# A change to a kernel

A Trainium2 kernel in raw Bass. Each change is traced through the code before it is run; then its result is given, and at the end why.

## The inputs

From the reference program:

~~~python
D_MODEL = 1024
BATCH = 1
SEQ = 256
DEPTH = 2
CHUNK = 64
N_A_LAYERS = DEPTH // 2
N_B_LAYERS = DEPTH - N_A_LAYERS
MIX_WIDTH = D_MODEL
MEM_TOKENS = 256
MEM_HEADS = 4
MEM_WIDTH = D_MODEL // 4
MEM_HEAD_DIM = MEM_WIDTH // MEM_HEADS
A_WIDTH = MIX_WIDTH - MEM_WIDTH
A_HEADS = 4
A_HEAD_DIM = A_WIDTH // A_HEADS
A_CONV = 4
B_HEAD_DIM = 64
B_HEADS = A_WIDTH // B_HEAD_DIM
B_WIDTH = B_HEADS * B_HEAD_DIM
BAND_CHUNKS = 9
BAND = BAND_CHUNKS * CHUNK
KV_PAD = BAND - CHUNK
MAX_REL = 128
REL_SIZE = MAX_REL + CHUNK
D_FF = ((8 * D_MODEL // 3 + 127) // 128) * 128
FFN_CONV = 3
A_IN = 4 * A_WIDTH + 2 * A_HEADS + MEM_WIDTH
B_IN = B_WIDTH + MEM_WIDTH
EPS = 1e-6
GRID_W = 64
CTX_LEN = 256
NA_HEADS = 8
NA_HEAD_DIM = 64
NA_WIDTH = NA_HEADS * NA_HEAD_DIM
NA_KH = 8
NA_KW = 16
HG_HEADS = 4
HG_KEY_DIM = 128
HG_VAL_DIM = 128
HG_KEY = HG_HEADS * HG_KEY_DIM
HG_VAL = HG_HEADS * HG_VAL_DIM
HG_CHUNK = 32
D_FF_2 = 2816
CONV_W = 3
N_EVEN = (DEPTH + 1) // 2
N_ODD = DEPTH // 2
def setup_inputs(seed=0):
    out = dict(first_inputs(seed))
    for name, value in second_inputs(seed + 1).items():
        if name != "x":
            out[name + "_2"] = value
    return out
def setup_inputs(seed=0):
    import zlib
    import numpy as np
    out = dict(_drawn_inputs(seed))
    spreads = {}
    factors = {'a_conv_b': 6.293,
     'ffn_conv_b': 3.687,
     'norm_mix_w_2': 4.556,
     'norm_ffn_w_2': 5.873,
     'na_rpb_2': 8.0,
     'hg_lb_logits_2': 8.0,
     'hg_norm_w_2': 8.0,
     'od_conv_b_2': 64.0,
     'ffn_conv_b_2': 8.0,
     'final_norm_w_2': 8.228}
    for name, (base, spread) in spreads.items():
        noise = np.random.default_rng([zlib.crc32(name.encode()), seed]).standard_normal(out[name].shape)
        drawn = base * np.exp(spread * noise) if base else spread * noise
        out[name] = __import__('jax').numpy.asarray(drawn.astype(out[name].dtype))
    for name, factor in factors.items():
        out[name] = (out[name] * factor).astype(out[name].dtype)
    return out
~~~

## The kernel

This version passes the check below. Parts that the changes do not touch are left out, as marked.

~~~python
import concourse.bass as bass
from concourse import mybir
from contextlib import ExitStack
FP = mybir.dt.float32
FR = mybir.dt.float32r
U32 = mybir.dt.uint32
ACT = mybir.ActivationFunctionType
ALU = mybir.AluOpType
AXX = mybir.AxisListType.X
P = 128
D = 1024
KB = D // P
# ... lines 13 to 20 left out
HGH = 4
CH = 32
NCH = T // CH
B_BESIDE = """kv_v0 kv_v0 b_q0 b_q0 ada kv_k1 kv_k1 ada kv_v1 kv_v1 ada b_q1 b_q1 ada kv_k2 kv_k2 ada kv_v2 kv_v2 ada
              b_q2 b_q2 ada ada ada ada ada ada ada ada ada ada""".split()
A_BESIDE = "a_v0 a_v0 a_v1 a_v1 a_v2 a_v2 a_qk0 a_qk0 a_qk1 a_qk1".split()
def beside(order, prefix):
    out = []
    for n, name in enumerate(order):
        if name == "ada":
            out.append((f"{prefix}{order[:n].count(name)}", 1, "ada", None))
        elif name not in order[:n]:
            kind = "tm" if name[:-1] in ("kv_v", "a_v") else "fm"
            out.append((name, 1, kind, "lat2" if name.startswith("b_q") else "lat"))
    return out
STREAM = [
    ("mk0", 1, "fm", "ctx"), ("mv0", 1, "tm", "ctx"),
    ("a_qm", 1, "fm", "lat"), *beside(A_BESIDE, None), ("a_qk", 4, "fm", "lat"), ("a_o", 3, "fm", "lat"),
# ... lines 39 to 45 stand in the diff
    ("e_hi1", 1, "tm2", "both"), ("ada_h3", 3, "ada", None),
    ("e_hg1", 1, "fm", "lat"), ("e_nk0", 1, "fm2", "both"), ("ada_h4", 6, "ada", None),
    ("e_nk1", 1, "fm2", "both"), ("ada_h5", 6, "ada", None),
    ("e_nq", 2, "fm", "lat"), ("e_nv", 2, "tm2", "both"),
    ("e_out", 4, "fm", "mix"), ("ffn2", 3 * NI, "ffn", "lat"),
    ("o_b", 4, "fm", "lat"), ("o_cu", 8, "fm", "lat"), ("o_out", 4, "fm", "mix"), ("ffn3", 3 * NI, "ffn", "lat"),
]
class Job:
    def __init__(self, unit, kind, half, src, number, banked):
        self.unit, self.kind, self.half, self.src = unit, kind, half, src
        self.number, self.banked = number, banked
def plan():
    jobs, unit, number, banked, last, ada, seen, split = {}, 0, 0, 0, [], {}, 0, [0]
    for name, units, kind, src in STREAM:
        out = []
        if kind == "ada":
            ada[name] = seen
            seen += units
        for u in range(units):
            for half in range(2 if kind.endswith("2") else 1):
                fills = kind != "ada" and not (kind == "ffn" and ffn_kind(u) == "down")
                out.append(Job(unit + u, kind, half, src, number, banked if fills else None))
                number += kind != "ada"
                banked += fills
            last.append(number)
            split.append(split[-1] + (kind != "ada"))
        jobs[name] = out
        unit += units
    return jobs, unit, last, ada, split
# ... lines 75 to 78 left out
JOBS, NU, LAST, ADA, SPLIT = plan()
MODS = [(n, j) for n in ADA for j in JOBS[n]]
ADA_UNITS = {j.unit for _, j in MODS}
# ... lines 82 to 84 left out
H_BESIDE = [JOBS["e_ff1"], JOBS["e_hg0"] + JOBS["e_hq1"], JOBS["e_fb1"], JOBS["e_hi1"],
            [JOBS["e_hg1"][0], JOBS["e_nk0"][0]], [JOBS["e_nk0"][1]], [JOBS["e_nk1"][0]], [JOBS["e_nk1"][1]]]
H_ADA = ADA["ada_h0"]
def pieces_beside(order, prefix):
    out = {}
    for n, name in enumerate(order):
        if name == "ada":
            out[n] = ("ada", f"{prefix}{order[:n].count(name)}")
# ... lines 93 to 98 left out
for _n, _w in [("mix_g", 16), ("ffn_g", 16), ("kv_g", 8), ("fin_g", 8), ("mix_w2", 16), ("ffn_w2", 16),
               ("fin_w2", 8), ("a_conv", 60), ("a_head", 6), ("ffn_conv", 4 * NI * 8), ("od_conv", 32),
               ("ada_b", 96), ("hg_lb", 16), ("hg_w", 4), ("cc", 16), ("gate_b", 8)]:
# ... lines 102 to 111 left out
def build(nc, io, out):
    JN = JOBS
    with ExitStack() as ctx:
# ... lines 115 to 133 left out
        lb = sb("lb", [P, 4, 2, HGH])
# ... lines 135 to 140 left out
        arena = sb("arena", [P, arena_floats])
# ... lines 142 to 193 left out
        hv = area(4096, 4, 512)
# ... lines 195 to 205 left out
        nv = hv
# ... lines 207 to 214 left out
        def vc(name, c=0, n=1):
            at = VECS[name][0] + c
            return vec[:, at:at + n]
# ... lines 218 to 256 left out
        job_done, job_evac = sem("job_done"), sem("job_evac")
        out_done = sem("out_done")
        dve_step, act_step = sem("dve_step"), sem("act_step")
        R = {n: sem(n) for n in (
# ... lines 261 to 266 left out
            "lb_in", "lb_exp", "hg_fg", "hg_g", "hg_b", "hg_bd", "hg_e", "hg_kd", "hg_vb", "hg_att", "hg_kdt",
# ... lines 268 to 276 left out
        def stored(name):
            return JOBS[name][-1].banked + 1
# ... lines 279 to 325 left out
        def _(act):
            A = nc.scalar
            made, stats, applied, copied = [0], [0], [0], [0]
            def hi(v):
# ... lines 330 to 332 left out
                A.activation(whi[v % RING][:], raw[v % RING][:], ACT.Copy).then_inc(unit_hi, 1)
            def rows_out():
                name, j = MODS[copied[0]]
                act.wait_ge(*used(j.unit))
                if copied[0]:
                    act.wait_ge(R["ada_turned"], copied[0])
                A.activation(ada_row[:], m_rows, ACT.Copy).then_inc(R["ada_out"], 1)
                copied[0] += 1
            def upto(v):
                while made[0] <= min(v, NU - 1):
                    if made[0] not in ADA_UNITS:
                        hi(made[0])
                    made[0] += 1
            def jobs(name, after=None):
                for n, j in enumerate(JOBS[name]):
                    upto(j.unit + 2)
                    if after:
                        act.wait_ge(job_evac, j.banked + 1)
                        after(n, j)
            def square(src, i):
                A.activation(sq[:, 2 * i:2 * i + 2, :], src[:, 2 * i:2 * i + 2, :], ACT.Square) \
                    .then_inc(R["sq_done"], 1)
            def root():
                stats[0] += 1
                act.wait_ge(R["rv_done"], stats[0])
                A.activation(rs[:], var[:], ACT.Sqrt).then_inc(R["rs_done"], 1)
# ... lines 359 to 363 left out
            def apply(shift=None, col=0, before=None):
# ... lines 365 to 368 left out
                for k in range(KB):
                    act.wait_ge(R["t_done"], base + k + 1)
                    dst = h_hi[:, k, col:col + T]
                    if shift is None:
                        A.activation(dst, t[:, k, :], ACT.Copy).then_inc(R["h_hi_done"], 1)
                    else:
                        A.activation(dst, t[:, k, :], ACT.Identity, bias=shift(k)).then_inc(R["h_hi_done"], 1)
            def ffn_parts(n):
                return lambda i: (R["x_ready"], 4 * n + i + 1)
            def attention(tl, t0, g0, banks, beside={}, after={}):
                n = len(tl)
                SB_, PT_, OB = banks
                for i in range(n + 5):
                    if i < n:
# ... lines 383 to 386 left out
                        A.activation(a["p"][g % 3][:, 0:a["w"]], SB_[g % len(SB_)][:, 0:a["w"]], ACT.Exp,
                                     bias=small[g % 3][:, 0:1], accum_out=small[g % 3][:, 1:2]) \
                            .then_inc(R["at_exp"], 1)
                    if 0 <= i - 2 < n:
# ... lines 391 to 394 left out
                        A.activation(a["t"][g % 2][:, 0:a["w"]], PT_[g % len(PT_)][:, 0:a["w"]], ACT.Copy) \
                            .then_inc(R["at_pt"], 1)
                    if i >= 4 and (i - 4) % 4 == 3:
                        gg = (i - 4) // 4
                        act.wait_ge(R["at_o"], t0 + i - 3)
                        A.activation(mix_hi[:, tl[i - 4]["mix"], :], OB[(g0 + gg) % 2], ACT.Copy) \
                            .then_inc(R["mix_hi_done"], 1)
                    kind, j = beside.get(i, (None, None))
                    if kind == "ada":
                        rows_out()
                    elif kind == 0:
                        upto(j.unit + 2)
                    kind, j = beside.get(i - 2, (None, None))
                    if kind == 1 and j in after:
                        act.wait_ge(job_evac, j.banked + 1)
                        after[j]()
            def ffn(name, f, func):
                j0, u0, b0 = JOBS[name][0].number, JOBS[name][0].unit, JOBS[name][0].banked
                def wh(r, i):
# ... lines 414 to 416 left out
                    A.activation(whi[s][:], raw[s][:], ACT.Copy).then_inc(unit_hi, 1)
                def gate(i):
                    act.wait_ge(job_evac, i * 2 + (b0 + 1))
                    A.activation(f_s, f_y, func).then_inc(R["ffn_act"], 1)
                def hidden(i, down):
                    act.wait_ge(job_evac, i * 2 + (b0 + 2))
                    if down is not None:
                        act.wait_ge(job_done, down)
                    A.activation(hd_hi[:], f_h, ACT.Copy).then_inc(R["hdh_done"], 1)
# ... lines 426 to 454 left out
            A.activation(h_hi[:, :, T:512], t[:], ACT.Copy).then_inc(R["ctx_hi"], 1)
# ... lines 456 to 460 left out
            A.activation(sc[:].rearrange("p k n -> p (k n)"), vc("cc", 0, 16), ACT.Silu).then_inc(R["cc_ready"], 1)
# ... lines 462 to 465 left out
            def q_silu(n, j):
                dst = (aq if n < 3 else ak)[:, 2 * (n % 3):2 * (n % 3) + 2, :]
                A.activation(dst, m_y[n % 2], ACT.Silu).then_inc(R["q_silu"], 1)
            def o_sig(n, j):
                dst = ao[:, 2 * n:2 * n + 2, :]
                A.activation(dst, dst, ACT.Sigmoid).then_inc(R["o_sig"], 1)
# ... lines 472 to 474 left out
            A.activation(g_row[0:4, 2, :], g_row[0:4, 2, :], ACT.Exp).then_inc(R["gate_e"], 1)
            act.wait_ge(R["gate_e"], 1)
            A.activation(g_row[0:4, 2, :], g_row[0:4, 2, :], ACT.Ln, bias=1.0).then_inc(R["gate_l"], 1)
            jobs("a_qk", lambda n, j: q_silu(n + 2, j))
            act.wait_ge(R["row_ready"], 1)
            A.activation(g_row[0:4, 5, :], g_row[0:4, 5, :], ACT.Exp, scale=-1.0).then_inc(R["em_exp"], 1)
            def output_gate(n):
                j = JOBS["a_o"][n]
                act.wait_ge(job_evac, j.banked + 1)
                o_sig(n, j)
            upto(JOBS["a_o"][0].unit + 2)
            output_gate(0)
            for h in range(MH + 1):
                if h < MH:
# ... lines 489 to 491 left out
                    A.activation(m_e, m_arg, ACT.Exp).then_inc(R["ml_e"], 1)
                if h == 0:
                    upto(JOBS["a_o"][2].unit)
                    output_gate(1)
                if h:
# ... lines 497 to 500 left out
                    A.activation(m_sq[:, 0, :], Dn[2][:, 0:T], ACT.Square).then_inc(R["ml_sq"], 1)
                    A.activation(m_sq[pr:pr + 64, 1, :], Dn[2][pr:pr + 64, T:512], ACT.Square) \
                        .then_inc(R["ml_sq"], 1)
                    rows_out()
                    if h == MH:
                        upto(JOBS["mk1"][0].unit)
                    rows_out()
                if h == 2:
                    output_gate(2)
            upto(JOBS["mv1"][0].unit)
            act.wait_ge(R["ml_rv"], MH)
            A.activation(m_v, m_v, ACT.Sqrt).then_inc(R["ml_rs"], 1)
            for i in range(2):
                act.wait_ge(R["ml_h"], 4 * i + 4)
                A.activation(mix_hi[:, 3 * i:3 * i + 3, :], m_hm[:, 3 * i:3 * i + 3, :], ACT.Copy) \
                    .then_inc(R["mix_hi_done"], 1)
            jobs("mk1")
            jobs("mv1")
            jobs("a_out", lambda n, j: square(x, n))
            root()
            apply()
            ffn("ffn0", 0, ACT.Silu)
            stat(x, ffn_parts(0))
            apply(before=finished("ffn0"))
# ... lines 525 to 530 stand in the diff
            root()
            apply()
            ffn("ffn1", 1, ACT.Silu)
            stat(x, ffn_parts(1))
            applied[0] += 1
            stat(ctxx, lambda i: (ld["ctx"], 16))
            act.wait_ge(R["mod_ready"], 1)
            apply(lambda k: mod[:, 0, k, 1:2], T)
            stat(x, lambda i: (R["t_done"], KB * 5 + 2 * i + 2))
            apply(lambda k: mod[:, 0, k, 0:1])
            def f_sig(d, h):
                A.activation(hf[d][:, h, :], hf[d][:, h, :], ACT.Sigmoid).then_inc(R["hgf_sig"], 1)
            def silu(a):
                A.activation(a, a, ACT.Silu).then_inc(R["hgq_silu"], 1)
            def of(name, half=0):
# ... lines 546 to 555 stand in the diff
                    act.wait_ge(R["hg_fg"], e + 1)
                    A.activation(s_b[s], s_fg[s], ACT.Ln).then_inc(R["hg_g"], 1)
                if 0 < e <= 2 * HGH:
                    if e > 1:
                        rows_out()
                    act.wait_ge(R["hg_att"], e)
                    A.activation(s_kt.rearrange("p a b -> p (a b)"), Dn[1][:], ACT.Copy).then_inc(R["hg_kdt"], 1)
                    rows_out()
                if e < 2 * HGH:
                    act.wait_ge(R["hg_b"], e + 1)
                    if e > 1:
                        act.wait_ge(R["hg_o"], e - 1)
                    A.activation(s_q[s], s_b[s][:, 0:T], ACT.Exp).then_inc(R["hg_e"], 1)
                    A.activation(s_k[s], s_b[s][:, 0:T], ACT.Exp, scale=-1.0).then_inc(R["hg_e"], 1)
                    ends = s_b[s][:, CH - 1:T:CH] if s == 0 else s_b[s][:, 0:T:CH]
                    A.activation(s_dec[s][:], ends, ACT.Exp).then_inc(R["hg_e"], 1)
                    act.wait_ge(R["hg_bd"], e + 1)
                    A.activation(s_bd[s], s_bd[s], ACT.Exp).then_inc(R["hg_e"], 1)
                if 0 < e <= 2 * HGH:
                    rows_out()
                if e == 2 * HGH:
                    upto(JOBS["e_nq"][0].unit + 1)
                if e < 2 * HGH:
                    upto(H_BESIDE[e][-1].unit)
# ... lines 580 to 595 left out
                if e >= 2 and e % 2 == 0:
                    h = e // 2 - 1
                    act.wait_ge(R["hg_o"], e)
                    A.activation(hf[1][:, h, 0:T], N0[:, 0:T], ACT.Copy).then_inc(R["hg_sq"], 1)
                    A.activation(hf[0][:, h, 0:T], N0[:, 0:T], ACT.Square).then_inc(R["hg_sq"], 1)
                if e >= 3 and e % 2 == 1:
                    h = (e - 3) // 2
                    act.wait_ge(R["hg_rv"], h + 1)
                    A.activation(rs[:], var[:], ACT.Sqrt).then_inc(R["hg_rs"], 1)
                    act.wait_ge(R["hg_h"], h + 1)
                    A.activation(mix_hi[:, 4 + h, :], hf[0][:, h, T:512], ACT.Copy).then_inc(R["mix_hi_done"], 1)
# ... lines 607 to 618 left out
            def o_round(n, j):
                if n % 2:
                    act.wait_ge(R["od_h"], n // 2 + 1)
                    A.activation(mix_hi[:, n - 1:n + 1, :], ocv, ACT.Copy).then_inc(R["mix_hi_done"], 1)
# ... lines 623 to 629 left out
        def _(dve):
            V = nc.vector
            steps, made, stats, applied, rounded = [0], [0], [0], [0], [0]
            def step(ins):
                ins.then_inc(dve_step, 1)
                steps[0] = steps[0] + 1
            def sync():
                dve.wait_ge(dve_step, steps[0])
            def lo(v):
                dve.wait_ge(unit_hi, SPLIT[v] + 1)
                V.tensor_tensor(wlo[v % RING][:], raw[v % RING][:], whi[v % RING][:].bitcast(FP), ALU.subtract) \
                    .then_inc(raw_used[v % RING], 1)
            def upto(v):
                while made[0] <= min(v, NU - 1):
                    if made[0] not in ADA_UNITS:
                        lo(made[0])
                    made[0] += 1
            def bank(j):
                return L[j.banked % 2]
            def jobs(name, evac, after={}):
                for n, j in enumerate(JOBS[name]):
                    upto(j.unit + 2)
                    dve.wait_ge(job_done, j.number + 1)
                    evac(n, j, bank(j)).then_inc(job_evac, 1)
                    if n in after:
                        after[n]()
            def pair(ap):
                return ap.rearrange("p (a b) -> p a b", b=T)
            def stat(dim=D):
                dve.wait_ge(R["ss_done"], stats[0] + 1)
                stats[0] += 1
                step(V.tensor_scalar(var[:], N0[:, 0:T], 1.0 / dim, EPS, ALU.mult, ALU.add))
                sync()
                V.reciprocal(var[:], var[:]).then_inc(R["rv_done"], 1)
            def apply(g, src=None, dst=None, shift=None, col=0, before=None, to_h=True):
# ... lines 665 to 669 left out
                for k in range(KB + 1):
# ... lines 671 to 673 left out
                    if to_h and k:
# ... lines 675 to 677 left out
                        if shift is None:
                            V.tensor_tensor(a, t[:, q, :], b, ALU.subtract).then_inc(R["h_lo_done"], 1)
                        else:
                            V.scalar_tensor_tensor(a, t[:, q, :], shift(q), b, ALU.add, ALU.subtract) \
# ... lines 682 to 685 left out
            def conv(y, src, taps, bias, offsets):
                for n, (w, o) in enumerate(zip(taps, offsets)):
                    for c in range(2):
                        if n == 0:
                            ins = V.tensor_scalar(y[:, c, :], src[:, c, :], w(c), bias(c), ALU.mult, ALU.add)
                        else:
                            a, b = (0, T - o) if o > 0 else (-o, T)
                            d = y[:, c, o:T] if o > 0 else y[:, c, 0:T + o]
                            ins = V.scalar_tensor_tensor(d, src[:, c, a:b], w(c), d, ALU.mult, ALU.add)
# ... lines 695 to 698 left out
            def attention(tl, t0, g0, mixbase, banks, beside={}, evac=None, after={}):
                n = len(tl)
                SB_, PT_, OB = banks
                for i in range(n + 4):
# ... lines 703 to 707 left out
                    if 0 <= i - 1 < n:
                        a, g = tl[i - 1], t0 + i - 1
                        dve.wait_ge(R["at_exp"], g + 1)
                        step(V.reciprocal(small[g % 3][:, 2:3], small[g % 3][:, 1:2]))
# ... lines 712 to 714 left out
                    if i >= 4 and (i - 4) % 4 == 3:
# ... lines 716 to 718 left out
                        V.tensor_tensor(mix_lo[:, m, :], OB[(g0 + gg) % 2], mix_hi[:, m, :].bitcast(FP),
                                        ALU.subtract).then_inc(R["mix_lo_done"], 1)
                    kind, j = beside.get(i - 1, (None, None))
                    if kind == 0:
                        upto(j.unit + 2)
                    elif kind == 1:
                        dve.wait_ge(job_done, j.number + 1)
                        evac[j](bank(j)).then_inc(job_evac, 1)
                    if i in after:
                        after[i]()
            def residual(name, gate=None):
                def evac(n, j, b):
                    if gate is None:
                        dst = x[:, 2 * n:2 * n + 2, :]
                        return V.tensor_tensor(dst, dst, pair(b[:]), ALU.add)
                    d = [x[:, 2 * n + c, :] for c in range(2)]
                    step(V.scalar_tensor_tensor(d[0], b[:, 0:T], gate(2 * n), d[0], ALU.mult, ALU.add))
                    return V.scalar_tensor_tensor(d[1], b[:, T:512], gate(2 * n + 1), d[1], ALU.mult, ALU.add)
                jobs(name, evac)
            def ffn(name, f, offsets, gate=None):
                j0, u0, b0 = JOBS[name][0].number, JOBS[name][0].unit, JOBS[name][0].banked
                at = VECS["ffn_conv"][0] + 8 * NI * f
                g_bank, u_bank = L[b0 % 2], L[(b0 + 1) % 2]
                def wl(r, i):
                    s = (u0 + r) % RING
                    dve.wait_ge(unit_hi, i * 3 + (SPLIT[u0] + r + 1))
                    V.tensor_tensor(wlo[s][:], raw[s][:], whi[s][:].bitcast(FP), ALU.subtract).then_inc(raw_used[s], 1)
# ... lines 746 to 750 left out
                def convolve(i, g_job):
                    dve.wait_ge(job_done, g_job + 1)
                    conv(f_y, pair(g_bank[:]), [tap(i, n) for n in range(3)], tap(i, 3), offsets) \
                        .then_inc(job_evac, 1)
                def multiply(i, u_job):
                    dve.wait_ge(job_done, u_job + 1)
                    dve.wait_ge(R["ffn_act"], i + (f * NI + 1))
                    V.tensor_tensor(f_h, f_s, pair(u_bank[:]), ALU.mult).then_inc(job_evac, 1)
                def hidden(i):
                    dve.wait_ge(R["hdh_done"], i + (f * NI + 1))
                    V.tensor_tensor(hd_lo[:], f_h, hd_hi[:].bitcast(FP), ALU.subtract).then_inc(R["hdl_done"], 1)
# ... lines 762 to 792 left out
                for n in range(4):
# ... lines 794 to 797 left out
                    if gate is None:
                        dst = x[:, 2 * n:2 * n + 2, :]
                        V.tensor_tensor(dst, dst, pair(Dn[n][:]), ALU.add).then_inc(R["x_ready"], 1)
                    else:
                        for c in range(2):
                            dst = x[:, 2 * n + c, :]
                            ins = V.scalar_tensor_tensor(dst, Dn[n][:, c * T:c * T + T], gate(2 * n + c), dst,
                                                         ALU.mult, ALU.add)
# ... lines 806 to 811 left out
            V.tensor_tensor(h_lo[:, :, T:512], t[:], h_hi[:, :, T:512].bitcast(FP), ALU.subtract) \
# ... lines 813 to 818 left out
            apply(lambda k: vc("mix_g", k))
            jobs("mv0", to_mkv(0, 1))
            def qk_conv(n, j, b):
# ... lines 822 to 824 left out
                return conv(m_y[n % 2], pair(b[:]),
# ... lines 826 to 828 left out
            def gate_bias():
                dve.wait_ge(R["gate_tm"], 1)
                V.tensor_tensor(g_tm, M0[:, 0:16].rearrange("p (a b) -> p a b", b=8),
                                vc("gate_b", 0, 8).unsqueeze(1).to_broadcast([P, 2, 8]), ALU.add) \
# ... lines 833 to 839 left out
            def gate_scans():
                dve.wait_ge(R["gate_l"], 1)
                sync()
                step(V.tensor_tensor(g4[1], g4[1], g4[2], ALU.subtract))
                sync()
                step(V.tensor_tensor_scan(g4[3], ones[0:4, 0:1].to_broadcast([4, T]), g4[1], 0.0, ALU.mult, ALU.add))
                sync()
                step(V.tensor_tensor(g4[0], g4[0], g4[3], ALU.subtract))
# ... lines 848 to 850 left out
                step(V.tensor_tensor(g4[5], g4[3], g4[4], ALU.add))
# ... lines 852 to 862 left out
            jobs("a_qm", lambda n, j, b: V.tensor_scalar(qm, pair(b[:]), 0.125, None, ALU.mult))
            stores = {JOBS[f"a_v{n}"][0]: (lambda b, n=n: V.tensor_copy(av[:, :, 256 * n:256 * n + 256], pair(b[:])))
# ... lines 865 to 870 left out
            def output_gate(n):
                j = JOBS["a_o"][n]
                dve.wait_ge(job_done, j.number + 1)
                V.tensor_copy(ao[:, 2 * n:2 * n + 2, :], pair(bank(j)[:])).then_inc(job_evac, 1)
            upto(JOBS["a_o"][2].unit)
            output_gate(0)
            def weight_logs(h):
                dve.wait_ge(R["ml_s"], h + 1)
                step(V.tensor_copy(m_em[h % 2], Dn[1][:, T:512]))
                step(V.tensor_scalar(m_arg[:, 0:T], Dn[1][:, 0:T], g_col[:, 0, h:h + 1], 0.0, ALU.add, ALU.min))
                V.tensor_scalar(m_arg[:, T:T + P], Dn[1][:, P:T], g_col[:, 1, h:h + 1], 0.0, ALU.add, ALU.min) \
# ... lines 882 to 886 left out
            def numerator(h):
# ... lines 888 to 898 left out
                step(V.scalar_tensor_tensor(ao[:, full, :], Dn[2][:, 0:T], vc("a_head", full), ao[:, full, :],
                                            ALU.mult, ALU.mult))
                step(V.scalar_tensor_tensor(ao[hp, half, :], Dn[2][hp, T:512], vc("a_head", half)[hp],
                                            ao[hp, half, :], ALU.mult, ALU.mult))
            def variance(h):
                dve.wait_ge(R["ml_ss"], h + 1)
                sync()
                V.scalar_tensor_tensor(m_v[:, h, :], N0[:, 0:T], 1.0 / MD, m_d2, ALU.mult, ALU.add) \
# ... lines 907 to 910 left out
                V.reciprocal(m_v[:, h, :], m_v[:, h, :]).then_inc(R["ml_rv"], 1)
# ... lines 912 to 923 left out
            upto(JOBS["mk1"][0].unit)
# ... lines 925 to 930 left out
            upto(JOBS["mv1"][0].unit)
            for i in range(2):
# ... lines 933 to 935 left out
                V.tensor_tensor(mix_lo[:, b3, :], m_hm[:, b3, :], mix_hi[:, b3, :].bitcast(FP), ALU.subtract) \
# ... lines 937 to 941 left out
            apply(lambda k: vc("ffn_g", k))
            ffn("ffn0", 0, CAUSAL3)
            stat()
            apply(lambda k: vc("kv_g", k), before=finished("ffn0"))
            apply(lambda k: vc("mix_g", KB + k), col=T)
            def store_k(n):
                return lambda b: V.tensor_copy(bk[:, 2 * n:2 * n + 2, :], pair(b[:]))
            def store_v(n):
                return lambda b: V.tensor_copy(bv[:, :, 256 * n:256 * n + 256], pair(b[:]))
            def store_q(n):
                return lambda b: V.tensor_scalar(bq[:, 2 * n:2 * n + 2, :], pair(b[:]), 0.125, None, ALU.mult)
            jobs("kv_k0", lambda n, j, b: store_k(0)(b))
            jobs("b_qm", lambda n, j, b: V.tensor_scalar(bqm, pair(b[:]), 0.125, None, ALU.mult))
            def mask_band():
                dve.wait_ge(ld["band"], 16 * 2 * BH)
                V.memset(band[64:128, :, 64:128], NEG).then_inc(R["bias_ready"], 1)
                V.memset(band[64:128, :, P + 192:P + 256], NEG).then_inc(R["bias_ready"], 1)
            stores = {}
            for n in range(3):
                if n:
# ... lines 962 to 973 stand in the diff
                step(V.tensor_tensor(mod[:, layer, :, :], m_cols[:, 48 * layer:48 * layer + 48, :], bias, ALU.add))
                sync()
                for n, (slot, blk, c, name, at) in enumerate(gains):
                    ins = V.scalar_tensor_tensor(gain[:, slot, :], mod[:, layer, blk:blk + KB, c], 1.0,
                                                 vc(name, at, KB), ALU.add, ALU.mult)
                    if n == len(gains) - 1:
                        ins.then_inc(R["mod_ready"], 1)
                    else:
                        step(ins)
                dve.wait_ge(R["mod_ready"], layer + 1)
            stat()
            apply(lambda k: vc("fin_g", k), dst=x, to_h=False)
            modulation(0, [(0, 8, 1, "mix_w2", 0), (1, 8, 0, "mix_w2", 0), (2, 32, 0, "ffn_w2", 0)])
            stat()
            apply(lambda k: gain[:, 0, k:k + 1], src=ctxx, shift=lambda k: mod[:, 0, k, 1:2], col=T)
            stat()
            dve.wait_ge(R["h_lo_done"], rounded[0])
# ... lines 991 to 1011 stand in the diff
            dve.wait_ge(ld["hcons"], 16)
            chunk_mask = [cn("m_f"), cn("m_b")]
            resets = [cn("scan_f"), cn("scan_b")]
            def values(h):
                if h == 2:
                    dve.wait_ge(job_evac, JOBS["e_hi1"][0].banked + 1)
                for tb in range(2):
                    for c in range(4):
                        V.tensor_scalar(s_vb[:, tb, c * P:c * P + P], hv[:, tb, h * P:h * P + P],
                                        cn("row4")[:, c:c + 1], None, ALU.mult).then_inc(R["hg_vb"], 1)
            def forget(e):
                h, d = e // 2, e % 2
                dve.wait_ge(R["hgf_sig"], 4 * (h // 2) + 2 * d + h % 2 + 1)
                V.tensor_scalar(s_fg[d], hf[d][:, h, :], lb[:, 3, d, h:h + 1], lb[:, 2, d, h:h + 1],
                                ALU.mult, ALU.add).then_inc(R["hg_fg"], 1)
# ... lines 1027 to 1032 left out
            def decays(e):
                d = e % 2
                dve.wait_ge(R["hg_g"], e + 1)
                order = (lambda ap: ap[:, ::-1]) if d else (lambda ap: ap)
                V.tensor_tensor_scan(order(s_b[d]), order(resets[d]), order(s_b[d]), 0.0, ALU.mult, ALU.add) \
                    .then_inc(R["hg_b"], 1)
                step(V.tensor_scalar(s_fg[d], s_fg[d], -1.0, 1.0, ALU.mult, ALU.add))
                dve.wait_ge(R["hg_b"], e + 1)
                c3 = s_b[d][:, 0:T].rearrange("p (c n) -> p c n", n=CH)
                end = c3[:, :, 0:1] if d else c3[:, :, CH - 1:CH]
                cend = s_b[d][:, T:T + 1] if d else s_b[d][:, 511:512]
                step(V.tensor_tensor(s_bd[d][:, 0:T].rearrange("p (c n) -> p c n", n=CH),
                                     end.to_broadcast([P, NCH, CH]), c3, ALU.subtract))
                V.tensor_tensor(s_bd[d][:, T:512], cend.to_broadcast([P, T]), s_b[d][:, T:512], ALU.subtract) \
                    .then_inc(R["hg_bd"], 1)
            def states(e):
# ... lines 1049 to 1054 left out
                for a, b in zip(chunks[:-1], chunks[1:]):
                    ins = V.scalar_tensor_tensor(s_st[:, b, :], s_st[:, a, :], s_dec[e % 2][:, a:a + 1],
                                                 Dn[2 + a // 4][:, (a % 4) * P:(a % 4) * P + P], ALU.mult, ALU.add)
# ... lines 1058 to 1062 left out
            def decayed(e):
                h, d = e // 2, e % 2
                dve.wait_ge(R["hgq_silu"], 1 if h < 2 else 3)
                dve.wait_ge(R["hg_e"], 4 * e + 4)
                sync()
                step(V.tensor_tensor(s_q[d], s_q[d], hq[:, h, :], ALU.mult))
                step(V.tensor_tensor(s_k[d], s_k[d], s_fg[d][:, 0:T], ALU.mult))
                V.tensor_tensor(s_bd[d], s_bd[d], s_fg[d], ALU.mult).then_inc(R["hg_kd"], 1)
            homes = {}
            for n in range(2):
                homes[JOBS["e_ff1"][n]], homes[JOBS["e_fb1"][n]] = hf[0][:, 2 + n, :], hf[1][:, 2 + n, :]
                homes[JOBS["e_hi1"][n]] = hv[:, 2 * n:2 * n + 2, 256:512]
                homes[JOBS["e_nk0"][n]], homes[JOBS["e_nk1"][n]] = nk[n], nk[2 + n]
                homes[JOBS[f"e_hg{n}"][0]] = hg[:, 2 * n:2 * n + 2, :]
            homes[JOBS["e_hq1"][0]] = hq[:, 2:4, :]
            def store(j):
# ... lines 1079 to 1087 stand in the diff
                    h = i // 2 - 2
                    dve.wait_ge(R["hg_rs"], h + 1)
                    dve.wait_ge(R["hgq_silu"], 2 if h < 2 else 4)
                    step(V.scalar_tensor_tensor(hf[1][:, h, 0:T], hf[1][:, h, 0:T], vc("hg_w", h), rs[:],
                                                ALU.mult, ALU.mult))
                    sync()
                    V.tensor_tensor(hf[0][:, h, T:512], hf[1][:, h, 0:T], hg[:, h, :], ALU.mult) \
                        .then_inc(R["hg_h"], 1)
                if i < passes:
                    decays(i)
                if 1 < i <= passes + 1 and len(H_BESIDE[i - 2]) == 2:
                    store(H_BESIDE[i - 2][1])
                if 0 < i <= passes:
                    mask(i - 1)
                if i >= 4 and i % 2 == 0:
                    dve.wait_ge(R["mix_hi_done"], MIX["B"] + h + 1)
                    V.tensor_tensor(mix_lo[:, 4 + h, :], hf[0][:, h, T:512], mix_hi[:, 4 + h, :].bitcast(FP),
                                    ALU.subtract).then_inc(R["mix_lo_done"], 1)
                if i >= 3 and i % 2:
                    h = (i - 3) // 2
                    dve.wait_ge(R["hg_ss"], h + 1)
                    step(V.tensor_scalar(var[:], N0[:, T:512], 1.0 / P, EPS, ALU.mult, ALU.add))
                    sync()
                    V.reciprocal(var[:], var[:]).then_inc(R["hg_rv"], 1)
                if 0 < i <= passes:
                    store(H_BESIDE[i - 1][0])
                    states(i - 1)
                if i < passes:
                    decayed(i)
# ... lines 1117 to 1123 stand in the diff
            jobs("e_nq", lambda n, j, b: V.tensor_scalar(nq[:, 2 * n:2 * n + 2, :], pair(b[:]), 0.125, None, ALU.mult))
            jobs("e_nv", lambda n, j, b: V.tensor_copy(nv[:, 2 * (n % 2):2 * (n % 2) + 2, 256 * (n // 2):256 * (n // 2) + 256],
                                                       pair(b[:])))
            attention(T_N, len(T_A) + len(T_B), 10, MIX["hg"], WIDE)
            residual("e_out", lambda k: mod[:, 0, 16 + k, 0:1])
            stat()
            apply(lambda k: gain[:, 2, k:k + 1], shift=lambda k: mod[:, 0, 24 + k, 0:1])
            ffn("ffn2", 2, CENTRED3, lambda k: mod[:, 0, 40 + k, 0:1])
            stat()
            apply(lambda k: gain[:, 3, k:k + 1], shift=lambda k: mod[:, 1, k, 0:1])
            jobs("o_b", lambda n, j, b: V.tensor_copy(ogb[:, 2 * n:2 * n + 2, :], pair(b[:])))
            def c_or_u(n, j, b):
                if n % 2 == 0:
                    return V.tensor_copy(ogc, pair(b[:]))
                return V.tensor_tensor(ocu, ogc, pair(b[:]), ALU.mult)
            def short_conv(n):
                dve.wait_ge(job_evac, JOBS["o_cu"][2 * n + 1].banked + 1)
# ... lines 1141 to 1148 left out
                V.tensor_tensor(mix_lo[:, 2 * n:2 * n + 2, :], ocv, mix_hi[:, 2 * n:2 * n + 2, :].bitcast(FP),
                                ALU.subtract).then_inc(R["mix_lo_done"], 1)
            for n, j in enumerate(JOBS["o_cu"]):
                upto(j.unit + 2)
                dve.wait_ge(job_done, j.number + 1)
                c_or_u(n, j, bank(j)).then_inc(job_evac, 1)
                dve.wait_ge(job_evac, j.banked + 1)
# ... lines 1156 to 1162 left out
            apply(lambda k: vc("fin_w2", k), to_h=False)
        @block.tensor
        def _(pe):
# ... lines 1166 to 1171 left out
            def job(j, first=False, h_base=None, mixed=None, parts=(0, 1), order=range(KB)):
                s = j.unit % RING
                w = [r[s][:].rearrange("p (k n) -> p k n", n=256) for r in (whi, wlo)]
                rows = (mix_hi, mix_lo) if j.src == "mix" else (h_hi, h_lo)
                c0, cw = {"lat": (0, T), "lat2": (T, T), "mix": (0, T), "ctx": (T, T), "both": (0, 512)}[j.src]
                if 0 in parts:
                    pe.wait_ge(*used(j.unit))
                    if j.banked >= 2:
                        pe.wait_ge(job_evac, j.banked - 1)
                b = L[j.banked % 2]
                halves = (0,) if j.kind == "fm2" else parts
                def product(part, k, start, stop):
                    if j.kind in ("fm", "ffn"):
# ... lines 1185 to 1187 left out
                    elif j.kind == "fm2":
# ... lines 1189 to 1211 left out
            def jobs(name, fresh=False, after={}, mixed=None, order=range(KB)):
                for n, j in enumerate(JOBS[name]):
                    job(j, n == 0 and (fresh or mixed is not None), h_in[0] if fresh else None, mixed, order=order)
                    if n == 0 and fresh:
                        h_in[0] += KB
                    if n in after:
                        after[n]()
# ... lines 1219 to 1223 left out
            def modulate(n, first=False):
                v = MODS[n][1].unit
# ... lines 1226 to 1250 left out
            def attention(tl, t0, g0, mixbase, banks, beside={}, after={}):
# ... lines 1252 to 1254 left out
                for i in range(n + 3):
                    if i < n:
# ... lines 1257 to 1259 left out
                        if a["needs"]:
                            pe.wait_ge(job_evac, stored(a["needs"]))
# ... lines 1262 to 1269 left out
                    if kind == "ada":
# ... lines 1271 to 1296 left out
            def ffn(name, f):
                jl = JOBS[name]
                j0, u0, b0 = jl[0].number, jl[0].unit, jl[0].banked
                def chunk(r, i, which):
                    s = (u0 + r) % RING
                    pe.wait_ge(raw_used[s], i + ((u0 + r) // RING + 1))
                    pe.wait_ge(job_evac, i * 2 + (b0 + which - 1))
# ... lines 1304 to 1418 left out
                modulate(2 * h, h == 0)
                modulate(2 * h + 1)
            turn(7)
            jobs("mk1")
            jobs("mv1")
            residual("a_out", lambda k: MIX["memA"] + (k // 3 + 1 if k < 6 else 0), [6, 7, 0, 1, 2, 3, 4, 5])
            ffn("ffn0", 0)
            jobs("kv_k0", fresh=True)
            jobs("b_qm", fresh=True)
            attention(T_B, len(T_A), 2, MIX["ml"], NARROW, BESIDE_B)
            turn(23)
            residual("b_out", lambda k: MIX["memB"] + (k + 1 if k < 6 else 0), [6, 7, 0, 1, 2, 3, 4, 5])
            ffn("ffn1", 1)
            stat()
            stat()
            h_in[0] += KB
# ... lines 1435 to 1443 stand in the diff
            for e in range(2 * HGH):
                h, d = e // 2, e % 2
                pe.wait_ge(R["hg_kd"], e + 1)
                for tb in range(2):
                    mm(Dn[0][:, tb * P:tb * P + P], s_k[d][:, tb * P:tb * P + P], s_q[d][:, tb * P:tb * P + P],
                       start=True, stop=True)
                for b in range(4):
                    ins = nc.tensor.transpose(Dn[1][:, b * P:b * P + P], s_bd[d][:, b * P:b * P + P], ident)
                ins.then_inc(R["hg_att"], 1)
                modulate(H_ADA + 3 * e, e == 0)
                job(H_BESIDE[e][0])
                if d == 0 and h:
                    head_sums(h - 1)
# ... lines 1457 to 1464 stand in the diff
                for tb in range(2):
                    ins = mm(Dn[2 + tb][:], s_kt[:, tb, :], s_vb[:, tb, :], start=True, stop=True)
                ins.then_inc(R["hg_u"], 1)
                modulate(H_ADA + 3 * e + 1)
                if len(H_BESIDE[e]) == 2:
                    job(H_BESIDE[e][1])
                pe.wait_ge(R["hg_am"], e + 1)
                pe.wait_ge(R["hg_st"], e + 1)
                if d == 0 and h:
                    pe.wait_ge(R["hg_sq"], 2 * h)
                for tb in range(2):
                    mm(N0[:, tb * P:tb * P + P], hv[:, tb, h * P:h * P + P], s_am[d][:, tb * P:tb * P + P],
                       start=d == 0 and tb == 0, stop=False, skip_group_check=True)
                for c in range(NCH):
                    ins = mm(N0[:, c * CH:c * CH + CH], s_st[:, c, :], s_q[d][:, c * CH:c * CH + CH],
                             start=False, stop=d == 1 and c == NCH - 1, skip_group_check=True)
# ... lines 1481 to 1488 left out
            pe.wait_ge(job_evac, evacuated("e_out"))
# ... lines 1490 to 1497 left out
def kernel(**inputs):
# ... lines 1499 to 1517 left out
    wa, e, o = a["a_w_in"][0], a["ev_w_in_2"][0], a["od_w_in_2"][0]
    ev = [units(e[:, 512 * i:512 * i + 512]) for i in range(8)]
    oc, ou = units(o[:, D:2 * D]), units(o[:, 2 * D:])
    mem_kv = [units(a["mem_w_kv"][l]) for l in range(2)]
    ada = [units(a["ada_w_2"][l]) for l in range(2)]
    kv, bw = units(a["w_kv"]), units(a["b_w_in"][0])
    side = [n if n != "ada" else f"ada{B_BESIDE[:i].count(n)}" for i, n in enumerate(B_BESIDE)]
    by_name = {f"ada{n}": ada[0][8 + n] for n in range(16)}
    for n in range(3):
        by_name.update({f"kv_k{n}": kv[n], f"kv_v{n}": kv[3 + n], f"b_q{n}": bw[n]})
    up, up2 = a["ffn_w_up"], a["ffn_w_up_2"]
    stream = [
        mem_kv[0],
        units(wa[:, 3080:]), units(wa[:, 1536:2304]), units(wa[:, :1536]), units(wa[:, 2304:3072]), ada[0][:8], mem_kv[1],
        units(a["a_w_out"][0]),
# ... lines 1533 to 1539 stand in the diff
        units(o[:, :D]), np.stack([oc, ou], 1).reshape(8, P, 2048), units(a["od_w_out_2"][0]),
        ffn_units(up2[1][:, :FF], up2[1][:, FF:], a["ffn_w_down_2"][1]),
    ]
    def taps(w, b, order):
        return np.concatenate([cols(w[list(order)]).transpose(0, 2, 1), cols(b)[:, :, None]], axis=2)
    CAUSAL, CENTRED = (2, 1, 0), (1, 0, 2)
    ffn_taps = [taps(a["ffn_conv_w"][l], a["ffn_conv_b"][l], CAUSAL) for l in range(2)] + \
               [taps(a["ffn_conv_w_2"][l], a["ffn_conv_b_2"][l], CENTRED) for l in range(2)]
    parts = {
        "mix_g": cols(a["norm_mix_g"]), "ffn_g": cols(a["norm_ffn_g"]), "kv_g": cols(a["kv_norm_g"]),
        "fin_g": cols(a["final_g"]), "mix_w2": cols(a["norm_mix_w_2"]), "ffn_w2": cols(a["norm_ffn_w_2"]),
        "fin_w2": cols(a["final_norm_w_2"]),
        "a_conv": taps(a["a_conv_w"][0], a["a_conv_b"][0], (3, 2, 1, 0)),
        "a_head": cols(a["a_head_g"][0]),
        "ffn_conv": np.stack(ffn_taps, 1),
        "od_conv": taps(a["od_conv_w_2"][0], a["od_conv_b_2"][0], CENTRED),
        "ada_b": cols(a["ada_b_2"]), "hg_lb": cols(a["hg_lb_logits_2"]), "hg_w": cols(a["hg_norm_w_2"][0]),
# ... lines 1557 to 1600 left out
~~~

## The check

Each version is built for the chip and then run in the instruction-level simulator with its race detector on. The run must end, and the outputs must be finite and agree with the reference within bounds. A version can fail by a data race, a semaphore race, a deadlock, NaN or inf, wrong values, a read of memory that it has not written, or a refusal by the build. The simulator fills memory that was never written with NaN and refuses most reads of bytes that still belong to an earlier tile.

## Change 1, to the kernel above

~~~diff
--- before.py
+++ after.py
@@ -39,7 +39,7 @@
     ("ada_a", 8, "ada", None), ("mk1", 1, "fm", "ctx"), ("mv1", 1, "tm", "ctx"), ("a_out", 4, "fm", "mix"), ("ffn0", 3 * NI, "ffn", "lat"),
     ("kv_k0", 1, "fm", "lat"), ("b_qm", 1, "fm", "lat2"), *beside(B_BESIDE, "ada_b"),
     ("b_out", 4, "fm", "mix"), ("ffn1", 3 * NI, "ffn", "lat"),
-    ("e_ff0", 1, "fm2", "both"), ("e_fb0", 1, "fm2", "both"), ("e_hi0", 1, "tm2", "both"), ("e_hq0", 1, "fm", "lat"),
+    ("e_ff0", 1, "fm2", "both"), ("e_fb0", 1, "fm2", "both"), ("e_hq0", 1, "fm", "lat"), ("e_hi0", 1, "tm2", "both"),
     ("e_ff1", 1, "fm2", "both"), ("ada_h0", 3, "ada", None),
     ("e_hg0", 1, "fm", "lat"), ("e_hq1", 1, "fm", "lat"), ("ada_h1", 3, "ada", None),
     ("e_fb1", 1, "fm2", "both"), ("ada_h2", 3, "ada", None),
@@ -525,6 +525,8 @@
             apply(col=T)
             jobs("kv_k0")
             jobs("b_qm")
+            act.wait_ge(R["lb_in"], 1)
+            A.activation(lb[:, 0:2], lb[:, 0:2], ACT.Exp).then_inc(R["lb_exp"], 1)
             attention(T_B, len(T_A), 2, NARROW, BESIDE_B)
             upto(JOBS["b_out"][0].unit + 1)
             jobs("b_out", lambda n, j: square(x, n))
@@ -546,10 +548,7 @@
                 act.wait_ge(job_evac, JOBS[name][half].banked + 1)
             jobs("e_ff0", lambda n, j: f_sig(0, n if j.half == 0 else 1))
             jobs("e_fb0", lambda n, j: f_sig(1, n if j.half == 0 else 1))
-            jobs("e_hi0")
             jobs("e_hq0", lambda n, j: silu(hq[:, 0:2, :]))
-            act.wait_ge(R["lb_in"], 1)
-            A.activation(lb[:, 0:2], lb[:, 0:2], ACT.Exp).then_inc(R["lb_exp"], 1)
             for e in range(2 * HGH + 2):
                 s = e % 2
                 if e < 2 * HGH:
@@ -962,12 +961,25 @@
                     stores[JOBS[f"kv_k{n}"][0]] = store_k(n)
                 stores[JOBS[f"kv_v{n}"][0]] = store_v(n)
                 stores[JOBS[f"b_q{n}"][0]] = store_q(n)
+            lg = vc("hg_lb", 0, 16).rearrange("p (l d h) -> p l d h", l=2, d=2)
+            step(V.tensor_tensor(lb[:, 2], lg[:, 0], lg[:, 1], ALU.max))
+            sync()
+            step(V.tensor_tensor(lb[:, 0], lg[:, 0], lb[:, 2], ALU.subtract))
+            V.tensor_tensor(lb[:, 1], lg[:, 1], lb[:, 2], ALU.subtract).then_inc(R["lb_in"], 1)
             attention(T_B, len(T_A), 2, MIX["ml"], NARROW, BESIDE_B, stores, {5: mask_band})
             upto(JOBS["b_out"][0].unit + 1)
             residual("b_out")
             stat()
             apply(lambda k: vc("ffn_g", KB + k))
             ffn("ffn1", 1, CAUSAL3)
+            dve.wait_ge(R["lb_exp"], 1)
+            step(V.tensor_tensor(lb[:, 3], lb[:, 0], lb[:, 1], ALU.add))
+            sync()
+            step(V.reciprocal(lb[:, 3], lb[:, 3]))
+            sync()
+            step(V.tensor_tensor(lb[:, 2], lb[:, 0], lb[:, 3], ALU.mult))
+            sync()
+            step(V.tensor_scalar(lb[:, 3], lb[:, 2], -1.0, 1.0, ALU.mult, ALU.add))
             def modulation(layer, gains):
                 dve.wait_ge(R["ada_turned"], 24 * (layer + 1))
                 bias = vc("ada_b", 48 * layer, 48).unsqueeze(2).to_broadcast([P, 48, 2])
@@ -991,21 +1003,7 @@
             apply(lambda k: gain[:, 1, k:k + 1], shift=lambda k: mod[:, 0, k, 0:1])
             for d, name in ((0, "e_ff0"), (1, "e_fb0")):
                 jobs(name, lambda n, j, b, d=d: V.tensor_copy(hf[d][:, n, :], b[:]))
-            jobs("e_hi0", lambda n, j, b: V.tensor_copy(hv[:, 2 * n:2 * n + 2, 0:256], pair(b[:])))
             jobs("e_hq0", lambda n, j, b: V.tensor_copy(hq[:, 0:2, :], pair(b[:])))
-            lg = vc("hg_lb", 0, 16).rearrange("p (l d h) -> p l d h", l=2, d=2)
-            step(V.tensor_tensor(lb[:, 2], lg[:, 0], lg[:, 1], ALU.max))
-            sync()
-            step(V.tensor_tensor(lb[:, 0], lg[:, 0], lb[:, 2], ALU.subtract))
-            V.tensor_tensor(lb[:, 1], lg[:, 1], lb[:, 2], ALU.subtract).then_inc(R["lb_in"], 1)
-            dve.wait_ge(R["lb_exp"], 1)
-            step(V.tensor_tensor(lb[:, 3], lb[:, 0], lb[:, 1], ALU.add))
-            sync()
-            step(V.reciprocal(lb[:, 3], lb[:, 3]))
-            sync()
-            step(V.tensor_tensor(lb[:, 2], lb[:, 0], lb[:, 3], ALU.mult))
-            sync()
-            step(V.tensor_scalar(lb[:, 3], lb[:, 2], -1.0, 1.0, ALU.mult, ALU.add))
             step(V.memset(s_am[0], 0.0))
             step(V.memset(s_am[1], 0.0))
             sync()
@@ -1079,9 +1077,14 @@
                 dve.wait_ge(job_done, j.number + 1)
                 b = bank(j)[:]
                 V.tensor_copy(homes[j], b if j.kind == "fm2" else pair(b)).then_inc(job_evac, 1)
+            forget(0)
+            decays(0)
+            jobs("e_hi0", lambda n, j, b: V.tensor_copy(hv[:, 2 * n:2 * n + 2, 0:256], pair(b[:])), {0: lambda: decayed(0)})
+            upto(H_BESIDE[0][-1].unit)
+            dve.wait_ge(job_evac, stored("e_hi0"))
             values(0)
             passes = 2 * HGH
-            for i in range(passes + 3):
+            for i in range(1, passes + 3):
                 if i < passes:
                     forget(i)
                 if i >= 4 and i % 2 == 0:
@@ -1117,7 +1120,7 @@
                     upto(H_BESIDE[i][-1].unit)
                 if i == passes:
                     upto(JOBS["e_nq"][1].unit)
-                if i and i % 2 == 0 and i < passes:
+                if i % 2 == 0 and i < passes:
                     values(i // 2)
             upto(JOBS["e_nq"][0].unit + 1)
             modulation(1, [(3, 8, 0, "mix_w2", KB), (4, 32, 0, "ffn_w2", KB)])
@@ -1435,9 +1438,8 @@
             pe.wait_ge(R["mod_ready"], 1)
             jobs("e_ff0", fresh=True)
             jobs("e_fb0")
+            jobs("e_hq0")
             jobs("e_hi0")
-            jobs("e_hq0")
-            pe.wait_ge(job_evac, stored("e_hi0"))
             def head_sums(h):
                 pe.wait_ge(R["hg_sq"], 2 * h + 2)
                 mm(N0[:, T:512], ones[:, 0:P], hf[0][:, h, 0:T], start=True, stop=True).then_inc(R["hg_ss"], 1)
@@ -1457,8 +1459,8 @@
                 pe.wait_ge(R["hg_kdt"], e + 1)
                 if d == 0:
                     pe.wait_ge(R["hg_vb"], 8 * h + 8)
-                if e == 4:
-                    pe.wait_ge(job_evac, stored("e_hi1"))
+                if e % 4 == 0:
+                    pe.wait_ge(job_evac, stored("e_hi0" if e == 0 else "e_hi1"))
                 for tb in range(2):
                     mm(Dn[1][:, 0:P], s_kt[:, 2 + tb, :], hv[:, 2 + tb, h * P:h * P + P], start=tb == 0,
                        stop=tb == 1)
@@ -1533,7 +1535,7 @@
         ffn_units(up[0][:, FF:], up[0][:, :FF], a["ffn_w_down"][0]),
         np.stack([kv[0], bw[3]] + [by_name[n] for n in dict.fromkeys(side)]), units(a["b_w_out"][0]),
         ffn_units(up[1][:, FF:], up[1][:, :FF], a["ffn_w_down"][1]),
-        ev[4][:1], ev[5][:1], ev[6][:1], ev[3][:1], ev[4][1:], ada[1][:3], ev[7][:1], ev[3][1:], ada[1][3:6],
+        ev[4][:1], ev[5][:1], ev[3][:1], ev[6][:1], ev[4][1:], ada[1][:3], ev[7][:1], ev[3][1:], ada[1][3:6],
         ev[5][1:], ada[1][6:9], ev[6][1:], ada[1][9:12], ev[7][1:], ev[1][:1], ada[1][12:18], ev[1][1:], ada[1][18:],
         ev[0], ev[2], units(a["ev_w_out_2"][0]),
         ffn_units(up2[0][:, :FF], up2[0][:, FF:], a["ffn_w_down_2"][0]),
~~~

### Trace

1. Hunks in order.
 - `STREAM`: `e_hq0` now precedes `e_hi0`. This touches unit numbers, job numbers, banked numbers, `L` parity and `LAST`.
 - ACT: the wait on `lb_in` and the Exp of `lb[:, 0:2]` move ahead of `attention(T_B...)`.
 - ACT: `jobs("e_hi0")` and the old lb lines go.
 - DVE: the first lb part moves before `attention(T_B...)`; the second goes after `ffn1`.
 - DVE: the e_hi0 evacuation and the old lb block go from before the `s_am` memsets.
 - DVE: pass 0 is peeled, with the e_hi0 evacuation around `decayed(0)`, then a wait, `values(0)` and a loop from 1.
 - DVE: `if i and ...` loses `i and`.
 - PE: hq0 runs before hi0, and the wait on `stored("e_hi0")` moves into e == 0.
 - Host: `ev[3][:1]` and `ev[6][:1]` swap.

2. Stream against host. STREAM is now ff0, fb0, hq0, hi0, ff1. The host gives `ev[4][:1], ev[5][:1], ev[3][:1], ev[6][:1], ev[4][1:]`. `e_hq1` takes `ev[3][1:]` and `e_hi1` takes `ev[6][1:]`, so 3 is hq and 6 is hi. Weights and jobs agree.

3. Numbers. Let e_hq0 have unit u and banked b. Then e_hi0 has unit u+1 and banked b+1 and b+2, e_ff1 has unit u+2 and banked b+3 and b+4, and ada_h0 starts at u+3. `plan()` derives `number`, `banked`, `LAST` and `SPLIT` from STREAM. Each of the two swapped entries is one non-ada unit, so later numbers stay.

4. Is a weight split lost with ACT's `jobs("e_hi0")`? That call had `after=None`, so it did only `upto(j.unit + 2)`. `jobs("e_hq0", ...)` now does upto(u+2), which covers e_hi0 and e_ff1. The old later call reached u+3, an ada unit that is skipped by `if made[0] not in ADA_UNITS`. DVE's `jobs("e_hq0")` likewise does the lo parts up to u+2, and `jobs("e_hi0")` adds only u+3. No split is lost, and none is asked for more than two units ahead of the job being handled.

5. PSUM `L` reuse. `job` waits `job_evac >= j.banked - 1`.
 - e_hi0 half 0 (b+1) waits for b, so job b-1 is evacuated.
 - Half 1 (b+2) waits for b+1, so e_hq0 is evacuated.
 - e_ff1 half 0 (b+3) waits for b+2, so e_hi0 half 0 is evacuated.
 - e_ff1 half 1 (b+4) waits for b+3, so e_hi0 half 1 is out.
 
 DVE evacuates hq0, hi0[0], hi0[1], then the two ff1 halves through `store`, in banked order. The count on `job_evac` therefore keeps its meaning.

6. lb, first part. DVE writes `lb[:, 2]`, calls sync, writes `lb[:, 0]`, then writes `lb[:, 1]` with `lb_in`. The source `vc("hg_lb")` lies in `vec`, which earlier applies on the same queue already read through `vc("mix_g", k)`. ACT waits for `lb_in` 1. The semaphore sits on the last of the DVE writes; the Trainium skill page on the Vector engine describes a following op as not starting until the pipe empties, so `lb[:, 0]` precedes it. `lb` is its own `sb` buffer and not an arena slice, so attention scratch does not overlap it.

7. Could ACT's new wait deadlock? ACT stands after `jobs("b_qm")`, with both units and two more split, and with its applies issued. DVE reaches the lb block after evacuating kv_k0 and b_qm, which need PE, those splits and those applies. The printed DVE lines between define functions and fill `stores`; `mask_band` is called only at attention step 5. Nothing there waits on ACT's attention. The wait is met.

8. lb, second part. After ffn1 DVE waits for `lb_exp` 1, then does add, reciprocal, multiply and `1 - x`, each followed by sync except the last. The reads in `forget(0)` of `lb[:, 3]` and `lb[:, 2]` need that last write complete. `modulation(0, ...)` and the sync after the `s_am` memsets both come between and wait on every counted step. The overwrite of `lb[:, 2]` comes after the reader `lb[:, 1]`, whose completion ACT had to see before `lb_exp`. The only increments of `lb_in` and `lb_exp` are these single ones. Closed.

9. Peeled pass 0. The old i = 0 trip ran `forget(0)`, `decays(0)`, `decayed(0)` and the printed `upto(H_BESIDE[i][-1].unit)`. The guards `i >= 4`, `1 < i`, `0 < i` and `i >= 3` were all false. All four survive in order. `decayed` and `store` are defined above the new lines. The loop then starts at i = 1 with `forget(1)`. `values(i // 2)` runs at i = 2, 4 and 6, and `i and` was needed only for 0.

10. Does `decayed(0)` stall between the e_hi0 halves? It waits `hgq_silu` 1 and `hg_e` 4.
 - ACT gives silu after `job_evac` shows e_hq0, evacuated earlier on DVE.
 - ACT at e = 0 waits `hg_fg` 1 (`forget(0)`), issues Ln with `hg_g` 1, waits `hg_b` 1, does three Exps, waits `hg_bd` 1 and does the fourth.
 - `decays(0)` needs `hg_g` 1 and supplies `hg_b` and `hg_bd`.
 
 None of these needs e_hi0 half 1. PE meanwhile finishes half 1, needing only `job_evac` b+1, then waits for `hg_kd` 1. No cycle forms.

11. The middle of pass 0 on PE: `hg_kd` 1, attention products, `job(H_BESIDE[0][0])` needing count b+2 (given before `decayed(0)`), then `hg_kdt`, `hg_vb` 8 and `stored("e_hi0")` = b+3. DVE supplies b+3 straight after `decayed(0)`, then `values(0)` supplies 8. `values(0)` waits on nothing from PE, so this advances.

12. Who reads `hv` before it is written? DVE's `values(0)` reads rows 0 and 1, columns 0:128; it follows `dve.wait_ge(job_evac, stored("e_hi0"))`, so the same-engine read after write is fenced. PE's first `hv` reads in the printed loop are the Dn[1] product with `hv[:, 2 + tb, ...]` and the later N0 product, both below the moved wait. `head_sums` is skipped at h = 0 and names `hf`, not `hv`. For e = 1 to 3 the PE queue has passed that wait. At e = 4, `e % 4 == 0` picks `stored("e_hi1")` as before. ACT has no printed read of `hv` there. `values(1)` at i = 2 reads columns 128:256, already written.

13. Could the earlier scan scratch writes clobber something `hv` or e_hi0 needs? `hv` must coexist with `s_*` throughout the passes, and PE's e_hi0 job reads `h_hi`, `h_lo`, `whi` and `wlo`. The same rows of h must survive for e_ff1 and e_fb1, which run during those scratch writes. The hq write moved two jobs earlier, still after ffn1 and the modulation. The arena offsets are mostly omitted, so this rests on simultaneous liveness.

14. Races inside `decayed(0)`: the reads of s_q, s_k, s_bd and s_fg are covered by `hg_e` 4 and `sync()`, and `hq` by the silu count. `hg_fg`, `hg_b`, `hg_bd`, `hg_kd` and `hg_vb` each get the same number of increments in the same order. New operands match the old shapes and engines.

15. Weighing. No fault was met. The riskiest new accesses are PE's and DVE's first reads of the late-filled `hv`, closed by the moved `stored("e_hi0")` wait on PE and its twin before `values(0)`. The chance of a cycle around `decayed(0)` closes on ACT needing only passes of DVE issued earlier. The remaining doubt is the omitted arena layout. The forecast is a pass.

Verdict before the run: it passes the check (chance of passing: 91 in 100).

### Result

The version passed the check. It also gave the right result on a Trainium2 chip.

## Why change 1 passed

A near version failed with a data race:

~~~text
RaceCondition: Single-core race (core 0)
READ(arena) without proper synchronization with prior op WRITE(arena) which is DVE instruction #733, but this READ is only synchronized with DVE instructions through #732.
Prior Instruction I-2901 : DVE TensorCopy wait:S[job_done]>=107 out=[dt.float32@arena_set+4096:[[14848, 128], [512, 2], [1, 256]]] in=[dt.float32@L0_set:[[512, 128], [1, 512]]]  update:S[job_evac]++1
[cut]
~~~

From that version to this one:

~~~diff
--- before.py
+++ after.py
@@ -1082,4 +1082,5 @@
             jobs("e_hi0", lambda n, j, b: V.tensor_copy(hv[:, 2 * n:2 * n + 2, 0:256], pair(b[:])), {0: lambda: decayed(0)})
             upto(H_BESIDE[0][-1].unit)
+            dve.wait_ge(job_evac, stored("e_hi0"))
             values(0)
             passes = 2 * HGH
~~~

The move most easily breaks at DVE's own read of `hv`. `values(0)` reads rows 0 and 1, columns 0:128, which the evacuation of `e_hi0` half 0 writes. Before the change, that evacuation was followed by counted steps, among them the `s_am` memsets, and a `sync()` before `values(0)`. The change puts the evacuation after `decays(0)`, with no later fence over it except `dve.wait_ge(job_evac, stored("e_hi0"))`.

The near version lacks only that line. Its message names the TensorCopy into `arena` at 4096 with shape `[512, 2], [1, 256]`. Since `hv = area(4096, 4, 512)`, that is half 0 into rows 0 and 1. The reader is not named; likely it is the first `tensor_scalar` of `values(0)`. "Only synchronized ... through #732" fits: `decayed(0)` waits for `hg_e` 4, which rests on `hg_bd` from the last instruction of `decays(0)`, just before the copy.

The deciding rule comes from the message and the Trainium skill's Vector engine page: queue order and DRAIN do not make a same-engine read after write safe. PE's direct `hv` reads are fenced separately by the wait moved to `e == 0`. The near version on a chip: not run.

The trace in hindsight. The forecast was right. Step 12 decided it: it names the DVE wait before `values(0)` and the bytes read, rows 0 and 1, columns 0:128. Step 11 recounts correctly: `stored("e_hi0")` is b+3. Step 6 leans on "not starting until the pipe empties"; the page calls that a start-to-start gap, not a data-visibility fence, so the support is weak, although ACT there waits on a semaphore of the later DVE write. Step 13 rests on left-out arena offsets. The simulator pass settles that layout and the absence of a cycle in `decayed(0)` for the simulator; the chip run gave the right result too.

To carry over. When an evacuation moves later on the Vector engine, past the `sync()` that used to cover it, check that a semaphore wait covering its completion stands before the same engine reads those bytes.
